# A change to a kernel

A Trainium2 kernel in Tile. Each change is traced through the code before it is run; then its result is given, and at the end why.

## The inputs

From the reference program:

~~~python
D_MODEL = 1024
BATCH = 1
SEQ = 256
DEPTH = 2
RMS_EPS = 1e-6
Q_BLOCK = 128
NEG_INF = -1e30
T5_BUCKETS = 32
T5_MAX_EXACT = T5_BUCKETS // 2
T5_MAX_DISTANCE = 1024
DIFF_HEADS = 4
DIFF_HEAD_DIM = 64
DIFF_QK_WIDTH = DIFF_HEADS * 2 * DIFF_HEAD_DIM
DIFF_V_WIDTH = DIFF_HEADS * 2 * DIFF_HEAD_DIM
MOBA_HEADS = 4
MOBA_HEAD_DIM = 128
MOBA_BLOCK = 256
MOBA_TOPK = 3
MOBA_Q_CHUNK = 32
MOBA_WIDTH = MOBA_HEADS * MOBA_HEAD_DIM
MLA_HEADS = 8
MLA_Q_RANK = 256
MLA_KV_RANK = 128
MLA_NOPE_DIM = 64
MLA_ROPE_DIM = 32
MLA_V_DIM = 64
MLA_WIDTH = MLA_HEADS * MLA_V_DIM
ROPE_THETA = 10000.0
N_BRANCH = 3
BRANCH_WIDTH = 512
N_BIAS_HEADS = DIFF_HEADS + MOBA_HEADS
D_FF = 4 * D_MODEL
IN_SPLITS = (DIFF_QK_WIDTH, DIFF_QK_WIDTH, DIFF_V_WIDTH,
             MOBA_WIDTH, MOBA_WIDTH, MOBA_WIDTH,
             MLA_Q_RANK, MLA_KV_RANK, MLA_ROPE_DIM,
             N_BRANCH * D_MODEL)
IN_OFFSETS = tuple(sum(IN_SPLITS[:i + 1]) for i in range(len(IN_SPLITS) - 1))
def setup_inputs(seed: int = 0) -> dict:
    key = jax.random.key(seed)
    ks = jax.random.split(key, 20)
    def nrm(k, shape, scale):
        return jax.random.normal(k, shape, jnp.float32) * scale
    x = nrm(ks[0], (BATCH, SEQ, D_MODEL), 1.0)
    offsets = jax.random.randint(ks[1], (BATCH, 1), 0, 4096, dtype=jnp.int32)
    positions = offsets + jnp.arange(SEQ, dtype=jnp.int32)[None, :]
    return {
        'x': x,
        'positions': positions,
        'rel_bias': nrm(ks[2], (T5_BUCKETS, N_BIAS_HEADS), 0.5),
        'norm_mix_pre': 1.0 + nrm(ks[3], (DEPTH, D_MODEL), 0.05),
        'norm_mix_post': 1.0 + nrm(ks[4], (DEPTH, D_MODEL), 0.05),
        'norm_mlp_pre': 1.0 + nrm(ks[5], (DEPTH, D_MODEL), 0.05),
        'norm_mlp_post': 1.0 + nrm(ks[6], (DEPTH, D_MODEL), 0.05),
        'w_in': nrm(ks[7], (DEPTH, D_MODEL, D_IN), D_MODEL ** -0.5),
        'diff_lambda': nrm(ks[8], (DEPTH, 4, DIFF_HEAD_DIM), 0.1),
        'diff_subln': 1.0 + nrm(ks[9], (DEPTH, 2 * DIFF_HEAD_DIM), 0.05),
        'mla_q_norm': 1.0 + nrm(ks[10], (DEPTH, MLA_Q_RANK), 0.05),
        'mla_w_uq': nrm(ks[11], (DEPTH, MLA_Q_RANK, MLA_HEADS * (MLA_NOPE_DIM + MLA_ROPE_DIM)), MLA_Q_RANK ** -0.5),
        'mla_kv_norm': 1.0 + nrm(ks[12], (DEPTH, MLA_KV_RANK), 0.05),
        'mla_w_ukv': nrm(ks[13], (DEPTH, MLA_KV_RANK, MLA_HEADS * (MLA_NOPE_DIM + MLA_V_DIM)), MLA_KV_RANK ** -0.5),
        'w_branch': nrm(ks[14], (DEPTH, N_BRANCH, BRANCH_WIDTH, D_MODEL), BRANCH_WIDTH ** -0.5),
        'w_out': nrm(ks[15], (DEPTH, D_MODEL, D_MODEL), D_MODEL ** -0.5),
        'w_up': nrm(ks[16], (DEPTH, D_MODEL, D_FF), D_MODEL ** -0.5),
        'w_down': nrm(ks[17], (DEPTH, D_FF, D_MODEL), D_FF ** -0.5),
    }
def setup_inputs(seed=0):
    import zlib
    import numpy as np
    out = dict(_drawn_inputs(seed))
    spreads = {}
    factors = {'mla_q_norm': 5.9, 'mla_kv_norm': 3.0}
    for name, (base, spread) in spreads.items():
        noise = np.random.default_rng([zlib.crc32(name.encode()), seed]).standard_normal(out[name].shape)
        drawn = base * np.exp(spread * noise) if base else spread * noise
        out[name] = __import__('jax').numpy.asarray(drawn.astype(out[name].dtype))
    for name, factor in factors.items():
        out[name] = (out[name] * factor).astype(out[name].dtype)
    return out
~~~

## The kernel

This version passes the check below.

~~~python
import math
from contextlib import ExitStack
import concourse.bass as bass
import concourse.tile as tile
from concourse import mybir
from concourse.masks import make_identity
from concourse._compat import with_exitstack
F32 = mybir.dt.float32
BF16 = mybir.dt.bfloat16
F32R = mybir.dt.float32r
I32 = mybir.dt.int32
AF = mybir.ActivationFunctionType
OP = mybir.AluOpType
D = 1024
S = 256
DEPTH = 2
KT = D // 128
EPS = 1e-6
NEG = -1e30
D_FF = 4096
OFF = dict(dq=0, dk=512, dv=1024, mq=1536, mk=2048, mv=2560, c=3072, g=3488)
CW = 416
MAGIC = 12582912.0
PI_PARTS = (3.140625, 0.00096893310546875, -1.2814998626708984e-06, 1.979060471057892e-09,
            5.115907697472721e-12)
SIN_COEF = (1.0, -0.1666666716337204, 0.008333330973982811, -0.00019840845197904855,
            2.7524476990947733e-06, -2.3874981991411914e-08)
BUCKET_START = tuple(range(17)) + (21, 27, 35, 46, 59, 77, 99, 128, 166, 216)
@with_exitstack
def trunk(ctx: ExitStack, tc: tile.TileContext, x, positions, rel_bias, norm_mix_pre, norm_mix_post,
          norm_mlp_pre, norm_mlp_post, w_in, diff_lambda, diff_subln, mla_q_norm, mla_w_uq,
          mla_kv_norm, mla_w_ukv, w_branch, w_out, w_up, w_down, onehot, inv_freq, out):
    nc = tc.nc
    PSUM = bass.MemoryType.PSUM
    consts = ctx.enter_context(tc.tile_pool(name="consts", bufs=1))
    raws = ctx.enter_context(tc.tile_pool(name="raws", bufs=5))
    whi = ctx.enter_context(tc.tile_pool(name="whi", bufs=6))
    wlo = ctx.enter_context(tc.tile_pool(name="wlo", bufs=6))
    slab = ctx.enter_context(tc.tile_pool(name="slab", bufs=13))
    souts = ctx.enter_context(tc.tile_pool(name="souts", bufs=6))
    gpool = ctx.enter_context(tc.tile_pool(name="gates", bufs=6))
    work = ctx.enter_context(tc.tile_pool(name="work", bufs=1))
    prep = ctx.enter_context(tc.tile_pool(name="prep", bufs=3))
    small = ctx.enter_context(tc.tile_pool(name="small", bufs=4))
    dram = ctx.enter_context(tc.tile_pool(name="dram", bufs=1, space=bass.MemoryType.DRAM))
    p_acc = ctx.enter_context(tc.tile_pool(name="pacc", bufs=4, space=PSUM))
    p_mm = ctx.enter_context(tc.tile_pool(name="pmm", bufs=2, space=PSUM))
    p_tr = ctx.enter_context(tc.tile_pool(name="ptr", bufs=2, space=PSUM))
    def slab_tile(shape, name):
        return slab.tile(shape, F32, tag="slab", name=name)
    def slab_r(name):
        return slab.tile([128, 2, 2, 256], F32R, tag="slab", name=name)
    def out_r(name):
        return souts.tile([128, 2, 2, 256], F32R, tag="souts", name=name)
    def work_tile(name, tag, n, bufs):
        return work.tile([128, n], F32, tag=tag, name=name, bufs=bufs)
    def prep_tile(name, n=512):
        return prep.tile([128, n], F32, tag="prep", name=name)
    def acc_tile(name):
        return p_acc.tile([128, 512], F32, tag="acc", name=name)
    def mm_tile(name):
        return p_mm.tile([128, 512], F32, tag="mm", name=name)
    def tr_tile(name):
        return p_tr.tile([128, 512], F32, tag="tr", name=name)
    def small_tile(name, n=2, bufs=4):
        return small.tile([128, n], F32, tag=name, name=name, bufs=bufs)
    n_rows = 16 + 16 + 4 + 2 + 2
    rows0 = consts.tile([16, 128], F32, name="rows0")
    rows1 = consts.tile([n_rows - 16, 128], F32, name="rows1")
    nc.scalar.dma_start(rows0, norm_mix_pre.rearrange("l (k p) -> (l k) p", p=128))
    ident = consts.tile([128, 128], F32, name="ident")
    make_identity(nc, ident[:])
    halves = consts.tile([128, 8], F32, name="halves")
    nc.gpsimd.memset(halves, -0.5)
    junk = consts.tile([128, 512], BF16, name="junk")
    nc.scalar.activation(junk[:, :8], halves, AF.Exp)
    x_keep = dram.tile([2, 128, D], F32, name="x_keep")
    def load_x(t, src):
        r = slab_tile([128, D], "x")
        for h in range(2):
            nc.sync.dma_start(r[:, h * 512:(h + 1) * 512], src[:, h * 512:(h + 1) * 512])
        return r
    def more_rows():
        nc.gpsimd.dma_start(rows1[0:16], norm_mlp_pre.rearrange("l (k p) -> (l k) p", p=128))
        nc.gpsimd.dma_start(rows1[16:20], mla_q_norm.rearrange("l (k p) -> (l k) p", p=128))
        nc.gpsimd.dma_start(rows1[20:22], mla_kv_norm)
        nc.gpsimd.dma_start(rows1[22:24], diff_subln)
    cols = consts.tile([128, n_rows], F32, name="cols")
    def setup_cols(rows, at, n):
        p = acc_tile("pcols")
        nc.tensor.transpose(p[:, :n], rows[:], ident[:n, :n])
        nc.vector.tensor_copy(cols[:, at:at + n], p[:, :n])
    def rpow(o, v, n):
        nc.gpsimd.tensor_tensor(o, v, halves[:, :n], op=OP.pow)
    def order_after(i, before):
        tc.add_manual_dep(i.ins, before.ins.name,
                          mybir.DependencyInfo(mybir.DependencyClass.NoSync, mybir.DependencyReason.DATA),
                          reason="issue order of one engine")
    def split(dst_hi, dst_lo, src, quick=False):
        if quick:
            nc.vector.tensor_copy(dst_hi, src)
        else:
            nc.scalar.activation(dst_hi, src, AF.Copy)
        nc.vector.tensor_tensor(dst_lo, src, dst_hi.bitcast(F32), op=OP.subtract)
    def chunk(src, nk, c, name, parts=None, spare=None, quick=False):
        n = nk * c
        raw = raws.tile([128, 1024], F32, tag="raw", name=f"raw_{name}")
        rv = raw[:, :n].rearrange("p (k c) -> p k c", k=nk)
        nc.sync.dma_start(rv, src)
        if spare is None:
            hi = whi.tile([128, 1024], F32R, tag="hi", name=f"hi_{name}")
            lo = wlo.tile([128, 1024], F32R, tag="lo", name=f"lo_{name}")
        else:
            pool, tag = spare
            hi = pool.tile([128, 1024], F32R, tag=tag, name=f"hi_{name}")
            lo = pool.tile([128, 1024], F32R, tag=tag, name=f"lo_{name}")
        if parts is None:
            split(hi[:, :n], lo[:, :n], raw[:, :n], quick)
        else:
            at = 0
            for v in parts(raw):
                m = v.shape[1] * v.shape[2]
                o = [t[:, at:at + m].rearrange("p (a b) -> p a b", a=v.shape[1]) for t in (hi, lo)]
                split(o[0], o[1], v)
                at += m
        return [(hi[:, k * c:(k + 1) * c], lo[:, k * c:(k + 1) * c]) for k in range(nk)]
    def wslice(w2d, k0, nk, c0, c):
        return w2d[k0 * 128:(k0 + nk) * 128, c0:c0 + c].rearrange("(k p) c -> p k c", p=128)
    def load_t(w2d, c0, c, name, kts=KT):
        nk = 1024 // c
        r = []
        for k0 in range(0, kts, nk):
            r += chunk(wslice(w2d, k0, nk, c0, c), nk, c, f"{name}_{k0}")
        return r
    def load_f(w2d, c0, name, kts=KT):
        r = []
        for k0 in range(0, kts, 4):
            r += chunk(wslice(w2d, k0, 4, c0, 256), 4, 256, f"{name}_{k0}")
        return [[(h[:, b * 128:(b + 1) * 128], l[:, b * 128:(b + 1) * 128]) for h, l in r] for b in range(2)]
    def mm3(ps, stat, mov, first, last):
        (sh, sl), (mh, ml) = stat, mov
        i = nc.tensor.matmul(ps, sh, mh, start=first, stop=False)
        nc.tensor.matmul(ps, sh, ml, start=False, stop=False)
        nc.tensor.matmul(ps, sl, mh, start=False, stop=last)
        return i
    def mm_group(ps, stats, movs):
        n = len(stats)
        for i in range(n):
            mm3(ps, stats[i], movs[i], i == 0, i == n - 1)
    def toks(act, t):
        return [(h[:, t * 128:(t + 1) * 128], l[:, t * 128:(t + 1) * 128]) for h, l in act]
    def new_act(name):
        return [slab_r(f"{name}{p}") for p in range(4)]
    def act_views(tiles):
        return [(tiles[k // 2][:, 0, k % 2, :], tiles[k // 2][:, 1, k % 2, :]) for k in range(KT)]
    def transpose_in(tiles, xt, t, wcol):
        for half in range(2):
            p = tr_tile("pin")
            for j in range(4):
                k = half * 4 + j
                tr = nc.tensor.transpose(p[:, j * 128:(j + 1) * 128], xt[:, k * 128:(k + 1) * 128], ident[:])
            f = prep_tile("xt")
            for j in range(4):
                k = half * 4 + j
                ev = nc.scalar.activation(f[:, j * 128:(j + 1) * 128], p[:, j * 128:(j + 1) * 128], AF.Copy,
                                     scale=cols[:, wcol + k:wcol + k + 1])
            for j in range(2):
                h = tiles[half * 2 + j]
                src = f[:, j * 256:(j + 1) * 256].rearrange("p (b s) -> p b s", b=2)
                hi, lo = h[:, 0, :, t * 128:(t + 1) * 128], h[:, 1, :, t * 128:(t + 1) * 128]
                nc.vector.tensor_copy(hi, src)
                nc.vector.tensor_tensor(lo, src, hi.bitcast(F32), op=OP.subtract)
        return tr, ev
    def mean_square(xt, ms, before=None):
        parts = small_tile("msp", 2)
        for h in range(2):
            i = nc.scalar.activation(junk, xt[:, h * 512:(h + 1) * 512], AF.Square, scale=1.0 / 32.0,
                                     accum_out=parts[:, h:h + 1])
            if before is not None:
                order_after(i, before)
        nc.vector.tensor_scalar(ms, parts[:, 0:1], parts[:, 1:2], EPS, op0=OP.add, op1=OP.add)
    def load_post(w, l, before):
        t = slab_tile([128, D], "wpost")
        row = w[l]
        i = nc.scalar.dma_start(t, bass.AP(tensor=row.tensor, offset=row.offset, ap=[[0, 128], [1, D]]))
        order_after(i, before)
        return t
    def post_norm(xt, ps2, wpost, eps_col):
        parts = small_tile("pnp", 2)
        yw = slab_tile([128, D], "yw")
        def weigh(h):
            nc.vector.tensor_tensor(yw[:, h * 512:(h + 1) * 512], ps2[h][:],
                                    wpost[:, h * 512:(h + 1) * 512], op=OP.mult)
        for h in range(2):
            nc.scalar.activation(junk, ps2[h][:], AF.Square, scale=1.0 / 32.0, accum_out=parts[:, h:h + 1])
            if h == 0:
                weigh(0)
        v = small_tile("pnv", 1)
        nc.vector.tensor_scalar(v, parts[:, 0:1], parts[:, 1:2], EPS if eps_col is None else eps_col,
                                op0=OP.add, op1=OP.add)
        q = small_tile("pnq", 1)
        rpow(q, v, 1)
        weigh(1)
        for h in range(2):
            s = slice(h * 512, (h + 1) * 512)
            nc.vector.scalar_tensor_tensor(xt[:, s], yw[:, s], q[:, 0:1], xt[:, s],
                                           op0=OP.mult, op1=OP.add)
    bias = consts.tile([128, 9, 256], F32, name="bias")
    rope_c = consts.tile([128, 2, 32], F32, name="rope_c")
    rope_s = consts.tile([128, 2, 32], F32, name="rope_s")
    lam = consts.tile([128, DEPTH], F32, name="lam")
    subc = consts.tile([128, DEPTH], F32, name="subc")
    def setup_bias():
        oh = prep_tile("oh", 256)[:32]
        nc.gpsimd.dma_start(oh, onehot)
        tab = consts.tile([32, 8], F32, name="tab")
        nc.gpsimd.dma_start(tab, rel_bias)
        p = tr_tile("pbias")
        nc.tensor.matmul(p[:8, :256], tab[:], oh[:], start=True, stop=True)
        cb = prep_tile("cb", 384)[:9]
        nc.gpsimd.memset(cb[:, 0:127], NEG)
        nc.gpsimd.memset(cb[:, 127:384], 0.0)
        nc.vector.tensor_copy(cb[:8, 127:383], p[:8, :256])
        scr = dram.tile([9, 384], F32, name="scr")
        nc.gpsimd.dma_start(scr, cb)
        a = scr[:]
        nc.gpsimd.dma_start(bias, bass.AP(tensor=a.tensor, offset=a.offset,
                                          ap=[[1, 128], [384, 9], [1, 256]]))
    def setup_rope():
        pi = consts.tile([128, 2], I32, name="posi")
        nc.gpsimd.dma_start(pi, positions.rearrange("o (t p) -> p (o t)", p=128))
        fr = consts.tile([128, 16], F32, name="freq")
        nc.gpsimd.dma_start(fr, bass.AP(tensor=inv_freq.tensor, offset=inv_freq.offset, ap=[[0, 128], [1, 16]]))
        pf = consts.tile([128, 2], F32, name="posf")
        nc.vector.tensor_copy(pf, pi)
        def rt(name):
            return consts.tile([128, 64], F32, name=name).rearrange("p (t j f) -> p t j f", t=2, j=2)
        ang, k, z, y, d = rt("ang"), rt("rk"), rt("rz"), rt("ry"), rt("rd")
        V = nc.vector
        for t in range(2):
            for j in range(2):
                V.tensor_scalar(ang[:, t, j, :], fr, pf[:, t:t + 1], None, op0=OP.mult)
        V.tensor_scalar(k[:, :, 0, :], ang[:, :, 0, :], 1.0 / math.pi, MAGIC, op0=OP.mult, op1=OP.add)
        V.tensor_scalar(k[:, :, 1, :], ang[:, :, 1, :], 1.0 / math.pi, 0.5, op0=OP.mult, op1=OP.add)
        V.tensor_scalar(k[:, :, 1, :], k[:, :, 1, :], MAGIC, None, op0=OP.add)
        V.tensor_scalar(k, k, MAGIC, None, op0=OP.subtract)
        V.tensor_scalar(d, k, 0.5, MAGIC, op0=OP.mult, op1=OP.add)
        V.tensor_scalar(d, d, MAGIC, 2.0, op0=OP.subtract, op1=OP.mult)
        V.tensor_tensor(d, k, d, op=OP.subtract)
        V.tensor_tensor(d, d, d, op=OP.mult)
        V.tensor_scalar(d, d, -2.0, 1.0, op0=OP.mult, op1=OP.add)
        V.tensor_scalar(k[:, :, 1, :], k[:, :, 1, :], 0.5, None, op0=OP.subtract)
        for c in PI_PARTS:
            V.scalar_tensor_tensor(ang, k, -c, ang, op0=OP.mult, op1=OP.add)
        V.tensor_tensor(z, ang, ang, op=OP.mult)
        V.tensor_scalar(y, z, SIN_COEF[5], SIN_COEF[4], op0=OP.mult, op1=OP.add)
        for c in SIN_COEF[3::-1]:
            V.tensor_tensor(y, y, z, op=OP.mult)
            V.tensor_scalar(y, y, c, None, op0=OP.add)
        V.tensor_tensor(y, y, ang, op=OP.mult)
        V.tensor_tensor(y, y, d, op=OP.mult)
        V.tensor_copy(rope_c[:, :, 0:16], y[:, :, 1, :])
        V.tensor_copy(rope_c[:, :, 16:32], y[:, :, 1, :])
        V.tensor_scalar(rope_s[:, :, 0:16], y[:, :, 0, :], -1.0, None, op0=OP.mult)
        V.tensor_copy(rope_s[:, :, 16:32], y[:, :, 0, :])
    def setup_lam():
        lv = prep_tile("lamv")
        nc.gpsimd.dma_start(lv, bass.AP(tensor=diff_lambda.tensor, offset=diff_lambda.offset,
                                        ap=[[0, 128], [1, DEPTH * 256]]))
        v4 = lv.rearrange("p (g two d) -> p g two d", two=2, d=64)
        pr = prep_tile("lamp", 256)
        pv = pr.rearrange("p (g d) -> p g d", d=64)
        nc.vector.tensor_tensor(pv, v4[:, :, 0, :], v4[:, :, 1, :], op=OP.mult)
        dots = consts.tile([128, 2 * DEPTH], F32, name="dots")
        nc.vector.tensor_reduce(dots, pv, axis=mybir.AxisListType.X, op=OP.add)
        nc.scalar.activation(dots, dots, AF.Exp)
        for l in range(DEPTH):
            li = 0.8 - 0.6 * math.exp(-0.3 * l)
            nc.vector.tensor_scalar(lam[:, l:l + 1], dots[:, 2 * l:2 * l + 1], dots[:, 2 * l + 1:2 * l + 2], li,
                                    op0=OP.subtract, op1=OP.add)
            nc.vector.tensor_scalar(subc[:, l:l + 1], cols[:, 38 + l:39 + l], -(1.0 - li), None, op0=OP.mult)
    last_exp = [None]
    def softmax(ps, brow):
        e = work_tile("e", "e", 384, 6)
        nm = small_tile("nm", 2, 6)
        sm = small_tile("sm", 2, 6)
        for qt, (c0, c1) in enumerate(((0, 128), (128, 384))):
            row = bias[:, brow, 0:c1 - c0]
            back = bass.AP(tensor=row.tensor, offset=row.offset + c1 - c0 - 1, ap=[row.ap[0], [-1, c1 - c0]])
            nc.vector.tensor_tensor_reduce(out=e[:, c0:c1], in0=ps[:, c0:c1], in1=back,
                                           scale=-1.0, scalar=3e38, op0=OP.add, op1=OP.min,
                                           accum_out=nm[:, qt:qt + 1])
            last_exp[0] = nc.scalar.activation(e[:, c0:c1], e[:, c0:c1], AF.Exp, bias=nm[:, qt:qt + 1],
                                               scale=-1.0, accum_out=sm[:, qt:qt + 1])
        return e, sm
    def scores(q, k):
        ps = acc_tile("sc")
        nc.tensor.matmul(ps[:, 0:128], q[:, 0:128], k[:, 0:128], start=True, stop=True)
        nc.tensor.matmul(ps[:, 128:384], q[:, 128:256], k, start=True, stop=True)
        return ps
    def transpose_p(p):
        ps = tr_tile("ppt")
        for j in range(3):
            nc.tensor.transpose(ps[:, j * 128:(j + 1) * 128], p[:, j * 128:(j + 1) * 128], ident[:])
        pt = work_tile("pt", "pt", 384, 2)
        nc.scalar.activation(pt, ps[:, :384], AF.Copy)
        return pt
    def normalize_p(e, sm):
        rs = small_tile("rs", 2, 6)
        nc.vector.reciprocal(rs, sm)
        nc.vector.tensor_scalar(e[:, 0:128], e[:, 0:128], rs[:, 0:1], None, op0=OP.mult)
        nc.vector.tensor_scalar(e[:, 128:384], e[:, 128:384], rs[:, 1:2], None, op0=OP.mult)
    def av_f(ps, pt, v0, v1):
        nc.tensor.matmul(ps, v0, pt[:, 0:256], start=True, stop=False)
        nc.tensor.matmul(ps[:, 128:256], v1, pt[:, 256:384], start=False, stop=True)
    def load_c(l, k1, n):
        r = []
        for k0 in range(k1, k1 + 2 * n, 2):
            r += chunk(wslice(w_in[l], k0, 2, OFF['c'], CW), 2, CW, f"c{l}_{k0}", quick=l == 0 and k0 < 4)
        return r
    def mixer(l, xs, tiles, wc, before):
        act = act_views(tiles)
        win = w_in[l]
        ms = small_tile("ms", 2, 2)
        rr = small_tile("rr", 2, 2)
        epst = small_tile("epst", 2, 2)
        rb = consts.tile([128, 256], F32, tag="rb", name="rb", bufs=1)
        wc = wc or load_c(l, 0, 4)
        pcs = []
        for t in range(2):
            pc = acc_tile("pc")
            mm_group(pc[:, :CW], toks(act, t), wc)
            pcs.append(pc)
            mean_square(xs[t], ms[:, t:t + 1], before if l == 0 or t else None)
        if l == 0:
            more_rows()
            setup_cols(rows1, 16, n_rows - 16)
        rpow(rr, ms, 2)
        nc.vector.tensor_scalar(epst, ms, EPS, None, op0=OP.mult)
        cq = slab_r("cq")
        ckv = slab_r("ckv")
        rope = work.tile([128, 2, 9, 32], F32, tag="rope", name="rope", bufs=1)
        cns = []
        for t in range(2):
            pc = pcs[t]
            cs = small_tile("cs", 2)
            nc.scalar.activation(junk[:, 0:256], pc[:, 0:256], AF.Square, scale=1.0 / 16.0, accum_out=cs[:, 0:1])
            nc.scalar.activation(junk[:, 256:384], pc[:, 256:384], AF.Square, scale=128.0 ** -0.5,
                                 accum_out=cs[:, 1:2])
            cv = small_tile("cv", 2)
            nc.vector.tensor_scalar(cv, cs, epst[:, t:t + 1], None, op0=OP.add)
            cr = small_tile("cr", 2)
            rpow(cr, cv, 2)
            cn = prep_tile("cn", 384)
            nc.scalar.activation(cn[:, 0:256], pc[:, 0:256], AF.Copy, scale=cr[:, 0:1])
            nc.vector.tensor_scalar(cn[:, 256:384], pc[:, 256:384], cr[:, 1:2], None, op0=OP.mult)
            nc.vector.tensor_scalar(rope[:, t, 8, :], pc[:, 384:416], rr[:, t:t + 1], None, op0=OP.mult)
            cns.append(cn)
        prb = tr_tile("prb")
        for t in range(2):
            nc.tensor.transpose(prb[:, t * 128:(t + 1) * 128], rr[:, t:t + 1].to_broadcast([128, 128]), ident[:])
        nc.vector.tensor_copy(rb, prb[:, :256])
        rb2 = rb[:, None, :].to_broadcast([128, 2, 256])
        def v_proj(off, name):
            w = load_t(win, off, 512, f"{name}{l}")
            v = slab_tile([128, 2, 512], name)
            for t in range(2):
                ps = mm_tile(f"p{name}")
                mm_group(ps[:], toks(act, t), w)
                nc.scalar.activation(v[:, t, :], ps[:], AF.Copy, scale=rr[:, t:t + 1])
            return v
        def qk_proj(off_q, off_k, p, scale, name):
            r = slab_tile([128, 2, 2, 256], f"{name}{p}")
            for j, off in ((0, off_q), (1, off_k)):
                w = load_f(win, off + p * 256, f"{name}{l}{p}{j}")
                ps = mm_tile(f"p{name}")
                for b in range(2):
                    mm_group(ps[:, b * 256:(b + 1) * 256], w[b], act)
                nc.vector.scalar_tensor_tensor(r[:, j], ps.rearrange("p (b s) -> p b s", b=2),
                                               scale if j == 0 else 1.0, rb2, op0=OP.mult, op1=OP.mult)
            return r
        def latents():
            for t in range(2):
                cn = cns[t]
                p = tr_tile("pcn")
                for j in range(3):
                    nc.tensor.transpose(p[:, j * 128:(j + 1) * 128], cn[:, j * 128:(j + 1) * 128], ident[:])
                for j, (dst, b, col) in enumerate(((cq, 0, 32 + 2 * l), (cq, 1, 33 + 2 * l), (ckv, 0, 36 + l))):
                    hi = dst[:, 0, b, t * 128:(t + 1) * 128]
                    lo = dst[:, 1, b, t * 128:(t + 1) * 128]
                    src = p[:, j * 128:(j + 1) * 128]
                    nc.scalar.activation(hi, src, AF.Copy, scale=cols[:, col:col + 1])
                    nc.vector.scalar_tensor_tensor(lo, src, cols[:, col:col + 1], hi.bitcast(F32),
                                                   op0=OP.mult, op1=OP.subtract)
        dv = v_proj(OFF['dv'], "dv")
        dqk = [qk_proj(OFF['dq'], OFF['dk'], p, 0.125, "dqk") for p in range(2)]
        if l == 0:
            setup_bias()
            setup_lam()
            setup_rope()
        latents()
        o_a = []
        for p in range(2):
            ot = out_r(f"oa{p}")
            o_a.append(ot)
            for hh in range(2):
                h = 2 * p + hh
                es, pss = [], []
                for c in range(2):
                    ps = scores(dqk[p][c * 64:(c + 1) * 64, 0, hh, :], dqk[p][c * 64:(c + 1) * 64, 1, hh, :])
                    pss.append(ps)
                    es.append(softmax(ps, h))
                (e1, s1), (e2, s2) = es
                ratio = small_tile("ratio", 2)
                nc.vector.reciprocal(ratio, s2)
                nc.vector.scalar_tensor_tensor(ratio, ratio, lam[:, l:l + 1], s1, op0=OP.mult, op1=OP.mult)
                se = small_tile("se", 2)
                nc.gpsimd.tensor_tensor(se, s1, s1, op=OP.mult)
                nc.gpsimd.tensor_scalar(se, se, EPS, None, op0=OP.mult)
                for qt, sl in ((0, slice(0, 128)), (1, slice(128, 384))):
                    nc.vector.scalar_tensor_tensor(e1[:, sl], e2[:, sl], ratio[:, qt:qt + 1], e1[:, sl],
                                                   op0=OP.mult, op1=OP.subtract)
                pt = transpose_p(e1)
                po = pss[0]
                vs = slice(h * 128, (h + 1) * 128)
                nc.tensor.matmul(po[:, 0:128], pt[:, 0:128], dv[:, 0, vs], start=True, stop=True)
                nc.tensor.matmul(po[:, 128:256], pt[:, 128:256], dv[:, 0, vs], start=True, stop=False)
                nc.tensor.matmul(po[:, 128:256], pt[:, 256:384], dv[:, 1, vs], start=False, stop=True)
                os_ = work_tile("os", "os", 256, 2)
                ss = small_tile("ss", 2)
                for qt in range(2):
                    nc.scalar.activation(os_[:, qt * 128:(qt + 1) * 128], po[:, qt * 128:(qt + 1) * 128], AF.Square,
                                         scale=128.0 ** -0.5, accum_out=ss[:, qt:qt + 1])
                nc.gpsimd.tensor_tensor(ss, ss, se, op=OP.add)
                sr = small_tile("sr", 2)
                rpow(sr, ss, 2)
                for qt in range(2):
                    nc.vector.tensor_scalar(os_[:, qt * 128:(qt + 1) * 128], po[:, qt * 128:(qt + 1) * 128],
                                            sr[:, qt:qt + 1], None, op0=OP.mult)
                pt2 = pss[1]
                for qt in range(2):
                    nc.tensor.transpose(pt2[:, qt * 128:(qt + 1) * 128], os_[:, qt * 128:(qt + 1) * 128], ident[:])
                hi, lo = ot[:, 0, hh, :], ot[:, 1, hh, :]
                nc.scalar.activation(hi, pt2[:, :256], AF.Copy, scale=subc[:, l:l + 1])
                nc.vector.scalar_tensor_tensor(lo, pt2[:, :256], subc[:, l:l + 1], hi.bitcast(F32),
                                               op0=OP.mult, op1=OP.subtract)
        mv = v_proj(OFF['mv'], "mv")
        mqk = [qk_proj(OFF['mq'], OFF['mk'], p, 128.0 ** -0.5, "mqk") for p in range(2)]
        o_b = []
        for p in range(2):
            ot = out_r(f"ob{p}")
            o_b.append(ot)
            for hh in range(2):
                h = 2 * p + hh
                ps = scores(mqk[p][:, 0, hh, :], mqk[p][:, 1, hh, :])
                e, sm = softmax(ps, 4 + h)
                normalize_p(e, sm)
                pt = transpose_p(e)
                vs = slice(h * 128, (h + 1) * 128)
                av_f(ps[:, :256], pt, mv[:, 0, vs], mv[:, 1, vs])
                split_out(ot, hh, ps)
        uq = []
        for k in range(2):
            uq += chunk(mla_w_uq[l][k * 128:(k + 1) * 128, :].rearrange("p (o c) -> p o c", o=1), 1, 768, f"uq{l}{k}",
                        lambda raw: [raw[:, :768].rearrange("p (h c) -> p h c", c=96)[:, :, 0:64],
                                     raw[:, :768].rearrange("p (h c) -> p h c", c=96)[:, :, 64:96]])
        (ukv,) = chunk(mla_w_ukv[l].rearrange("p (o c) -> p o c", o=1), 1, 1024, f"ukv{l}",
                       lambda raw: [raw.rearrange("p (h c) -> p h c", c=128)[:, :, 0:64],
                                    raw.rearrange("p (h c) -> p h c", c=128)[:, :, 64:128]])
        acq = [(cq[:, 0, j, :], cq[:, 1, j, :]) for j in range(2)]
        akv = [(ckv[:, 0, 0, :], ckv[:, 1, 0, :])]
        sc = 96.0 ** -0.5
        lqk = {}
        def sub(pairs, c0, c):
            return [(h[:, c0:c0 + c], lo[:, c0:c0 + c]) for h, lo in pairs]
        prq = mm_tile("prq")
        for t in range(2):
            mm_group(prq[:, t * 256:(t + 1) * 256], toks(acq, t), sub(uq, 512, 256))
        nc.scalar.activation(rope[:, :, 0:8, :], prq.rearrange("p (t h c) -> p t h c", t=2, c=32), AF.Copy)
        rots = []
        for t in range(2):
            ca = rope_c[:, t, None, :].to_broadcast([128, 9, 32])
            s0 = rope_s[:, t, None, 0:16].to_broadcast([128, 9, 16])
            s1 = rope_s[:, t, None, 16:32].to_broadcast([128, 9, 16])
            rot = prep_tile("rot", 288).rearrange("p (h c) -> p h c", c=32)
            rots.append(rot)
            nc.gpsimd.tensor_tensor(rot[:, :, 0:16], rope[:, t, :, 16:32], s0, op=OP.mult)
            nc.gpsimd.tensor_tensor(rot[:, :, 16:32], rope[:, t, :, 0:16], s1, op=OP.mult)
            nc.gpsimd.tensor_tensor(rope[:, t], rope[:, t], ca, op=OP.mult)
            nc.gpsimd.tensor_tensor(rot, rot, rope[:, t], op=OP.add)
        vl = slab_tile([128, 2, 512], "vl")
        for t in range(2):
            pv = mm_tile("pvl")
            mm_group(pv[:], toks(akv, t), sub([ukv], 512, 512))
            nc.scalar.activation(vl[:, t, :], pv[:], AF.Copy)
        prt = tr_tile("prt")
        for t in range(2):
            for g in range(2):
                nc.tensor.transpose(prt[:, g * 256 + t * 128:g * 256 + (t + 1) * 128],
                                    rots[t][:, 4 * g:4 * g + 4, :].rearrange("p h c -> p (h c)"), ident[:])
        prk = tr_tile("prk")
        for t in range(2):
            nc.tensor.transpose(prk[:32, t * 128:(t + 1) * 128], rots[t][:, 8, :], ident[:])
        qr = prep_tile("qr")
        nc.scalar.activation(qr, prt[:], AF.Copy, scale=sc)
        kr = prep_tile("kr", 256)
        nc.vector.tensor_copy(kr[:32], prk[:32, 0:256])
        o_c = []
        for p in range(2):
            g = p
            for par in range(2):
                lqk[g, par] = slab_tile([128, 2, 2, 256], f"lqk{g}{par}")
            pq = mm_tile("pqn")
            for j in range(2):
                mm_group(pq[:, j * 256:(j + 1) * 256], sub(uq, (2 * g + j) * 128, 128), acq)
            pk = mm_tile("pkn")
            for j in range(2):
                mm_group(pk[:, j * 256:(j + 1) * 256], sub([ukv], (2 * g + j) * 128, 128), akv)
            for par in range(2):
                qv = pq[par * 64:(par + 1) * 64].rearrange("p (j s) -> p j s", j=2)
                kv = pk[par * 64:(par + 1) * 64].rearrange("p (j s) -> p j s", j=2)
                nc.scalar.activation(lqk[g, par][0:64, 0], qv, AF.Copy, scale=sc)
                nc.vector.tensor_copy(lqk[g, par][0:64, 1], kv)
            for i in range(4):
                nc.vector.tensor_copy(lqk[g, i % 2][64:96, 0, i // 2, :],
                                      qr[32 * i:32 * i + 32, g * 256:(g + 1) * 256])
            for par in range(2):
                nc.vector.tensor_copy(lqk[g, par][64:96, 1], kr[:32, None, 0:256].to_broadcast([32, 2, 256]))
            ot = out_r(f"oc{p}")
            o_c.append(ot)
            for hh in range(2):
                hs = []
                for par in range(2):
                    qk = lqk[p, par]
                    ps = scores(qk[0:96, 0, hh, :], qk[0:96, 1, hh, :])
                    e, sm = softmax(ps, 8)
                    normalize_p(e, sm)
                    hs.append((4 * p + 2 * hh + par, ps, e))
                po = hs[0][1]
                for par, (h, _, e) in enumerate(hs):
                    pt = transpose_p(e)
                    vs = slice(h * 64, (h + 1) * 64)
                    av_f(po[par * 64:(par + 1) * 64, :256], pt, vl[:, 0, vs], vl[:, 1, vs])
                split_out(ot, hh, po)
        sig_after = last_exp[0]
        branches = [[(o[j // 2][:, 0, j % 2, :], o[j // 2][:, 1, j % 2, :]) for j in range(4)] for o in (o_a, o_b, o_c)]
        gs = {}
        for d in range(4):
            if d % 2 == 0:
                gt2 = [gpool.tile([128, 2, 512], F32, tag="g", name="g") for _ in range(3)]
            for b in range(3):
                w = load_f(win, OFF['g'] + b * D + d * 256, f"g{l}{b}{d}")
                pg = mm_tile("pg")
                for j in range(2):
                    mm_group(pg[:, j * 256:(j + 1) * 256], w[j], act)
                gt = gt2[b][:, d % 2, :]
                nc.vector.tensor_tensor(gt.rearrange("p (b s) -> p b s", b=2), pg.rearrange("p (b s) -> p b s", b=2),
                                        rb2, op=OP.mult)
                gs[b, d] = gt
        mixed = new_act("mixed")
        for d in range(4):
            m = None
            for b in range(3):
                i = nc.scalar.activation(gs[b, d], gs[b, d], AF.Sigmoid)
                order_after(i, sig_after)
                w = load_f(w_branch[l, b], d * 256, f"br{l}{b}{d}", kts=4)
                pb = acc_tile("pb")
                for j in range(2):
                    mm_group(pb[:, j * 256:(j + 1) * 256], w[j], branches[b])
                r = prep_tile("br")
                nc.vector.tensor_tensor(r, pb[:], gs[b, d], op=OP.mult)
                if m is None:
                    m = r
                else:
                    nc.gpsimd.tensor_tensor(m, m, r, op=OP.add)
            mv_ = m.rearrange("p (b s) -> p b s", b=2)
            nc.scalar.activation(mixed[d][:, 0], mv_, AF.Copy)
            nc.vector.tensor_tensor(mixed[d][:, 1], mv_, mixed[d][:, 0].bitcast(F32), op=OP.subtract)
        wpost = load_post(norm_mix_post, l, sig_after)
        mact = act_views(mixed)
        xs = [load_x(t, x[0, t * 128:(t + 1) * 128, :] if l == 0 else x_keep[t]) for t in range(2)]
        return out_proj(l, w_out[l], mact, wpost, xs)
    def split_out(ot, b, po):
        nc.scalar.activation(ot[:, 0, b], po[:, :256], AF.Copy)
        nc.vector.tensor_tensor(ot[:, 1, b], po[:, :256], ot[:, 0, b].bitcast(F32), op=OP.subtract)
    HELD = 5
    def acc_rows(acc, act, w, t, h, first, last):
        wh = (w[0][:, h * 512:(h + 1) * 512], w[1][:, h * 512:(h + 1) * 512])
        return mm3(acc[:], toks([act], t)[0], wh, first, last)
    def finish(accs, held, xs, wpost, eps_cols, nxt, wcol, stored=None):
        for t in range(2):
            for h in range(2):
                for i, (k, w, a) in enumerate(held):
                    m = acc_rows(accs[t][h], a, w, t, h, k == 0, i == len(held) - 1)
                    if t == 1 and h == 1 and i == 0 and nxt is not None:
                        order_after(m, tr)
                if t == 1 and h == 0 and nxt is not None:
                    tr, _ = transpose_in(nxt, xs[0], 0, wcol)
            post_norm(xs[t], accs[t], wpost, eps_cols[t])
            if stored is not None:
                for h in range(2):
                    nc.sync.dma_start(stored[t][:, h * 512:(h + 1) * 512], xs[t][:, h * 512:(h + 1) * 512])
        if nxt is not None:
            return transpose_in(nxt, xs[1], 1, wcol)[1]
    def out_proj(l, w2d, act, wpost, xs):
        tiles = new_act("h2")
        accs = [[acc_tile(f"po{t}{h}") for h in range(2)] for t in range(2)]
        held = []
        for k in range(KT):
            spare = (gpool, "g") if KT - HELD <= k < KT - HELD + 3 else None
            (w,) = chunk(wslice(w2d, k, 1, 0, D), 1, D, f"wo{l}_{k}", spare=spare)
            if k < KT - HELD:
                for t in range(2):
                    for h in range(2):
                        acc_rows(accs[t][h], act[k], w, t, h, k == 0, False)
            else:
                held.append((k, w, act[k]))
        ev = finish(accs, held, xs, wpost, [None, None], tiles, 16 + l * KT)
        return xs, tiles, ev
    def mlp(l, xs, tiles, before):
        act = act_views(tiles)
        ms = small_tile("ms2", 2, 2)
        ep = small_tile("ep", 2, 2)
        GN = D_FF // 512
        wu = w_up[l]
        us = {}
        relus = []
        def up(g):
            us[g] = [out_r(f"u{p}") for p in range(2)]
            if g == 0:
                w = load_t(wu, 0, 512, f"up{l}")
                for t in range(2):
                    ps = mm_tile("pu")
                    mm_group(ps[:], toks(act, t), w)
                    r = prep_tile("r")
                    relus.append(nc.scalar.activation(r, ps[:], AF.Relu))
                    nc.gpsimd.tensor_tensor(r, r, r, op=OP.mult)
                    pt = tr_tile("put")
                    for j in range(4):
                        nc.tensor.transpose(pt[:, j * 128:(j + 1) * 128], r[:, j * 128:(j + 1) * 128], ident[:])
                    for p in range(2):
                        hi = us[g][p][:, 0, :, t * 128:(t + 1) * 128]
                        lo = us[g][p][:, 1, :, t * 128:(t + 1) * 128]
                        src = pt[:, p * 256:(p + 1) * 256].rearrange("p (b s) -> p b s", b=2)
                        nc.scalar.activation(hi, src, AF.Copy)
                        nc.vector.tensor_tensor(lo, src, hi.bitcast(F32), op=OP.subtract)
                    mean_square(xs[t], ms[:, t:t + 1], before if t else None)
                return
            for p in range(2):
                w = load_f(wu, g * 512 + p * 256, f"up{l}{g}{p}")
                ps = mm_tile("pu")
                for j in range(2):
                    mm_group(ps[:, j * 256:(j + 1) * 256], w[j], act)
                r = prep_tile("r")
                nc.scalar.activation(r, ps[:], AF.Relu)
                rv = r.rearrange("p (b s) -> p b s", b=2)
                hi, lo = us[g][p][:, 0], us[g][p][:, 1]
                nc.scalar.activation(hi, rv, AF.Square)
                nc.gpsimd.tensor_tensor(r, r, r, op=OP.mult)
                nc.vector.tensor_tensor(lo, rv, hi.bitcast(F32), op=OP.subtract)
        accs = []
        held = []
        wd = w_down[l]
        def down(g):
            if not accs:
                accs.extend([acc_tile(f"pd{t}{h}") for h in range(2)] for t in range(2))
            for j in range(4):
                k = g * 4 + j
                n = k - (D_FF // 128 - HELD)
                spare = (gpool, "g") if 0 <= n < 3 else (slab, "slab") if n == 3 else None
                (w,) = chunk(wslice(wd, k, 1, 0, D), 1, D, f"wd{l}_{k}", spare=spare)
                a = (us[g][j // 2][:, 0, j % 2, :], us[g][j // 2][:, 1, j % 2, :])
                if n < 0:
                    for t in range(2):
                        for h in range(2):
                            acc_rows(accs[t][h], a, w, t, h, k == 0, False)
                else:
                    held.append((k, w, a))
        up(0)
        nc.vector.tensor_tensor(ep, ms, ms, op=OP.mult)
        nc.vector.tensor_scalar(ep, ep, EPS, None, op0=OP.mult)
        wpost = load_post(norm_mlp_post, l, relus[0])
        for g in range(1, GN):
            up(g)
            down(g - 1)
        down(GN - 1)
        nxt = new_act("h") if l + 1 < DEPTH else None
        stored = ([x_keep[t] for t in range(2)] if l + 1 < DEPTH
                  else [out[0, t * 128:(t + 1) * 128, :] for t in range(2)])
        ev = finish(accs, held, xs, wpost, [ep[:, t:t + 1] for t in range(2)], nxt, (l + 1) * KT, stored)
        return xs, nxt, ev
    xs = [slab_tile([128, D], "x") for _ in range(2)]
    def load_half(t, h):
        nc.sync.dma_start(xs[t][:, h * 512:(h + 1) * 512], x[0, t * 128:(t + 1) * 128, h * 512:(h + 1) * 512])
    load_half(0, 0)
    wc = load_c(0, 0, 1)
    load_half(0, 1)
    wc += load_c(0, 2, 1)
    load_half(1, 0)
    load_half(1, 1)
    wc += load_c(0, 4, 2)
    tiles = new_act("h")
    setup_cols(rows0, 0, 16)
    for t in range(2):
        _, ev = transpose_in(tiles, xs[t], t, 0)
    for l in range(DEPTH):
        xs, tiles, ev = mixer(l, xs, tiles, wc if l == 0 else None, ev)
        xs, tiles, ev = mlp(l, xs, tiles, ev)
_INS = ['x', 'positions', 'rel_bias', 'norm_mix_pre', 'norm_mix_post', 'norm_mlp_pre', 'norm_mlp_post',
        'w_in', 'diff_lambda', 'diff_subln', 'mla_q_norm', 'mla_w_uq', 'mla_kv_norm', 'mla_w_ukv',
        'w_branch', 'w_out', 'w_up', 'w_down']
def kernel(**inputs):
    import numpy as _np
    import concourse.bacc as _bacc
    import concourse.tile as _tile
    from concourse import mybir as _mybir
    from concourse.bass_utils import run_bass_kernel_spmd as _run
    onehot = _np.zeros((32, 256), _np.float32)
    for i in range(256):
        onehot[max(b for b, s in enumerate(BUCKET_START) if s <= i), i] = 1.0
    inv_freq = _np.float32(10000.0) ** (-_np.arange(16, dtype=_np.float32) * _np.float32(2.0) / _np.float32(32.0))
    nc = _bacc.Bacc("TRN2", target_bir_lowering=False, num_devices=1)
    arrays, args = {}, []
    for name in _INS + ['onehot', 'inv_freq']:
        a = {'onehot': onehot, 'inv_freq': inv_freq}.get(name)
        if a is None:
            a = _np.ascontiguousarray(inputs[name])
        arrays[f"in_{name}_dram"] = a
        args.append(nc.dram_tensor(f"in_{name}_dram", a.shape, _mybir.dt.from_np(a.dtype), kind="ExternalInput").ap())
    args.append(nc.dram_tensor("out_0_dram", (1, S, D), F32, kind="ExternalOutput").ap())
    with _tile.TileContext(nc, schedule_with_timeline_sim=True) as tc:
        trunk(tc, *args)
    r = _run(nc, [arrays], core_ids=[0])
    return r.results[0]["out_0_dram"]
~~~

## The check

Each version is built for the chip and then run in the instruction-level simulator with its race detector on. The run must end, and the outputs must be finite and agree with the reference within bounds. A version can fail by a data race, a semaphore race, a deadlock, NaN or inf, wrong values, a read of memory that it has not written, or a refusal by the build. The simulator fills memory that was never written with NaN and refuses most reads of bytes that still belong to an earlier tile. Tile gives a tile its slot at its first write; tiles of one tag take their slots in the order in which the code first writes them, while other ready work may be reordered; a deadlock over slots is found when the kernel is built.

## Change 1, to the kernel above

~~~diff
--- before.py
+++ after.py
@@ -146,13 +146,26 @@
     def mm_group(ps, stats, movs):
         n = len(stats)
         for i in range(n):
-            mm3(ps, stats[i], movs[i], i == 0, i == n - 1)
+            mm3(ps, stats[i][:2], movs[i][:2], i == 0, i == n - 1)
+    def mm_wide(ps, stats, movs):
+        n = len(stats)
+        main = ps[:, 0:256]
+        for i in range(n):
+            (sh, sl), (mh, _, mhl) = stats[i], movs[i]
+            nc.tensor.matmul(ps.rearrange("p (b s) -> p b s", b=2), sh, mhl, start=i == 0, stop=False)
+            nc.tensor.matmul(main, sl, mh, start=False, stop=i == n - 1)
+    def add_wide(o, ps):
+        t = prep_tile("wide", 256)
+        nc.scalar.activation(t, ps[:, 256:512], AF.Copy)
+        nc.vector.tensor_tensor(o, ps[:, 0:256], t, op=OP.add)
     def toks(act, t):
-        return [(h[:, t * 128:(t + 1) * 128], l[:, t * 128:(t + 1) * 128]) for h, l in act]
+        return [(a[0][:, t * 128:(t + 1) * 128], a[1][:, t * 128:(t + 1) * 128]) for a in act]
+    def both(tile, b):
+        return tile[:, 0, b, :], tile[:, 1, b, :], tile[:, :, b, :]
     def new_act(name):
         return [slab_r(f"{name}{p}") for p in range(4)]
     def act_views(tiles):
-        return [(tiles[k // 2][:, 0, k % 2, :], tiles[k // 2][:, 1, k % 2, :]) for k in range(KT)]
+        return [both(tiles[k // 2], k % 2) for k in range(KT)]
     def transpose_in(tiles, xt, t, wcol):
         for half in range(2):
             p = tr_tile("pin")
@@ -373,10 +386,12 @@
             r = slab_tile([128, 2, 2, 256], f"{name}{p}")
             for j, off in ((0, off_q), (1, off_k)):
                 w = load_f(win, off + p * 256, f"{name}{l}{p}{j}")
-                ps = mm_tile(f"p{name}")
+                s = prep_tile("sum")
                 for b in range(2):
-                    mm_group(ps[:, b * 256:(b + 1) * 256], w[b], act)
-                nc.vector.scalar_tensor_tensor(r[:, j], ps.rearrange("p (b s) -> p b s", b=2),
+                    ps = mm_tile(f"p{name}")
+                    mm_wide(ps, w[b], act)
+                    add_wide(s[:, b * 256:(b + 1) * 256], ps)
+                nc.vector.scalar_tensor_tensor(r[:, j], s.rearrange("p (b s) -> p b s", b=2),
                                                scale if j == 0 else 1.0, rb2, op0=OP.mult, op1=OP.mult)
             return r
         def latents():
@@ -648,15 +663,15 @@
                 return
             for p in range(2):
                 w = load_f(wu, g * 512 + p * 256, f"up{l}{g}{p}")
-                ps = mm_tile("pu")
+                r = prep_tile("r")
                 for j in range(2):
-                    mm_group(ps[:, j * 256:(j + 1) * 256], w[j], act)
-                r = prep_tile("r")
-                nc.scalar.activation(r, ps[:], AF.Relu)
+                    ps = mm_tile("pu")
+                    mm_wide(ps, w[j], act)
+                    add_wide(r[:, j * 256:(j + 1) * 256], ps)
+                nc.vector.scalar_tensor_tensor(r, r, 0.0, r, op0=OP.max, op1=OP.mult)
                 rv = r.rearrange("p (b s) -> p b s", b=2)
                 hi, lo = us[g][p][:, 0], us[g][p][:, 1]
-                nc.scalar.activation(hi, rv, AF.Square)
-                nc.gpsimd.tensor_tensor(r, r, r, op=OP.mult)
+                nc.scalar.activation(hi, rv, AF.Copy)
                 nc.vector.tensor_tensor(lo, rv, hi.bitcast(F32), op=OP.subtract)
         accs = []
         held = []
~~~

### Trace

1. The diff, in order.
   - `mm_group` slices its pairs with `[:2]`.
   - New `mm_wide` writes a whole 512-column "mm" bank with `sh` against `mhl`, then adds `sl` times `mh` into columns 0:256.
   - New `add_wide` takes a prep tile "wide" (tag "prep", `bufs=3`), copies columns 256:512 into it and adds columns 0:256 into `o`.
   - `toks` indexes `a[0]`, `a[1]`. New `both` and `act_views` give triples.
   - `qk_proj` takes prep tile "sum", uses one "mm" bank per `b`, and the final scale reads `s`.
   - `up(g>=1)` takes `r` earlier, uses one bank per `j`, squares the ReLU with `scalar_tensor_tensor` on Vector, and `hi` becomes a Copy. The GpSimd multiply goes.

2. Do the triples break a consumer that unpacks two? `mm3` unpacks `stat, mov` as pairs. `mm_group` now cuts both to two. `acc_rows` goes through `toks([act], t)[0]`, which returns pairs from either width. `acq`, `akv`, `branches` and the `a` of `down` are pairs, and reach only `mm_group` or `toks`. `mm_wide` receives `act` from `act_views`, so three names unpack. The shapes of the lists hold.

3. `mm_wide` operands: `tile[:, :, b, :]` on `[128, 2, 2, 256]` is [128, 2, 256] with element steps 512 and 1. It moves 512 columns, the hi half landing in output 0:256 and the lo half in 256:512. The output is 2048 bytes, exactly one bank. Stationary `sh` and the moving operand are both F32R. For i=0, `start` clears the bank and writes 512 columns; the second matmul with `start=False` adds to 0:256. For i=3 both add. For i=7 the second carries `stop`. The Trainium skill's PSUM page says a matmul without `first_mm` adds where the bit is set, and the first wide matmul set all 512 columns. The total is sh·mh + sl·mh in the left half and sh·ml in the right: the same three products as before.

4. `add_wide`: Scalar copies PSUM to SBUF, and Vector reads one PSUM input and one SBUF input. The one-PSUM-tensor limit on Vector is respected. Each accesses the bank after the matmuls under Tile's tracking. `s[:, 0:256]` and `s[:, 256:512]` are both written before the final read. The arithmetic is sound.

5. MLP: `max(r, 0) * r` is relu(r) squared, in place on equal access patterns. `hi` is a rounded copy, `lo` is `rv - hi`. Previously `hi` was Square of relu and `lo` used the squared `r`; the values match. `relus[0]` comes from the `g == 0` branch, which is untouched. Prep order there is wide0, r, wide1, with three slots: wide0 is free once r's first half is written, so two need be live at once. No other prep tile is held across the MLP loop.

6. Which prep tiles are live when `qk_proj` runs? In `mixer`, `cn = prep_tile("cn", 384)` is written for t=0 and t=1 and kept in `cns`. Their last readers are the transposes in `latents()`, which the code calls after `dqk = [...]`. So during `qk_proj` two of the three slots hold cn0 and cn1, unless `latents` is scheduled earlier. The old `qk_proj` used no prep tile; the new one does.

7. First trip, l=0, p=0, j=0, b=0. Prep first writes in code order: cn0, cn1, wide(b=0), sum, wide(b=1), and so on. The Scalar copy gives wide(b=0) the third slot. The next prep first write is `nc.vector.tensor_tensor(o, ps[:, 0:256], t, op=OP.add)` with `o` in `s`. That instruction reads `t`, so wide(b=0) cannot be released before it runs, and it needs a fourth slot to run. Live: cn0, cn1, wide. The sum tile can only get a slot if cn0 or cn1 is released.

8. Can `latents` be pulled ahead to free cn0? Its transposes need `ident`, cn and `p = tr_tile("pcn")`, tag "tr", two slots. First writes of that tag in layer 0 after `prb` are `pbias` (in `setup_bias`), then pcn for t=0, then pcn for t=1. `setup_bias` stands before `latents()` in code when `l == 0`. pcn therefore cannot be first written before pbias is.

9. Can pbias be written? Its matmul reads `oh`, which is `prep_tile("oh", 256)[:32]`, tag "prep", first written by a DMA. In prep order `oh` comes after all the wide and sum tiles of both `qk_proj` calls, the first sum included. So `oh` waits for sum, pbias waits for `oh`, pcn waits for pbias, release of cn0 waits for pcn's transpose, and sum waits for a release. The cycle is closed.

10. Does the same reasoning wrongly condemn the earlier code? There, prep order was cn0, cn1, oh, cb, lamv, lamp. `oh` took the third slot, pbias was written, `oh` was released, and `cb` took its place. After pbias, pcn needed only a tr slot, `prb` being free after its copy to `rb`. So the transposes could move ahead, and cn0 and cn1 be released before `lamp` wanted a slot beside `lamv`. That escape needs `oh` to get a slot, which the new sum tile now blocks.

11. Could another prep holder be what gives way? The earlier tiles, "xt" of `transpose_in`, are fully read by the hi and lo splits and released. Only cn0, cn1 and wide remain, and each has a pending reader. In layer 1, `setup_bias` is absent and pcn follows `prb` directly, so `latents` could move ahead; that does not help layer 0, which comes first.

12. The "mm" tag: two banks, each released after its `add_wide`. Here the first bank is also held by the blocked add, a consequence rather than a cause.

13. Weighing: the matmul regrouping, the operands and the values hold up. The prep slot cycle in layer 0 rests on tag order and three slots, so it exists on every schedule and would be found at build. The forecast is a deadlock over slots.

Verdict before the run: it deadlocks (chance of passing: 4 in 100).

### Result

The version deadlocked.

~~~text
DeadlockException: Deadlock detected!
Tile sum_398 (needed by I-418, InstTensorTensor from kernel.py::160) is waiting for a slot of tag 'prep' of pool 'prep' (bufs=3); all of that tag's slots are held by cn_289, cn_300, wide_416.
Tile pdqk_453 (needed by I-454, InstMatmult from kernel.py::155) is waiting for a slot of tag 'mm' of pool 'pmm' (bufs=2); all of that tag's slots are held by pdqk_399, pdqk_419.
Tile hi_mv0_0_897 (needed by I-899, InstActivation from kernel.py::103) is waiting for a slot of tag 'hi' of pool 'whi' (bufs=6); all of that tag's slots are held by hi_dqk001_0_442, hi_dqk001_4_448, hi_dqk010_0_497, hi_dqk010_4_503, hi_dqk011_0_551, hi_dqk011_4_557.
Tile raw_mqk000_4_979 (needed by I-980, InstDMACopy from kernel.py::109) is waiting for a slot of tag 'raw' of pool 'raws' (bufs=5); all of that tag's slots are held by raw_mqk000_0_973, raw_mv0_0_895, raw_mv0_2_901, raw_mv0_4_907, raw_mv0_6_913.
If the tiles on a line above must be live at the same time, raise bufs= for their tag or give some of them another tag.
  line 746, in kernel: with _tile.TileContext(nc, schedule_with_timeline_sim=True) as tc:
~~~

## Trying a fix

Steps 7 to 9 found this: `sum_398`, needed by I-418, finds `bufs=3` held by `cn_289`, `cn_300` and `wide_416`. `add_wide` can reach its sum without a second prep tile; copying into `o` itself supplies that without more SBUF.

~~~diff
--- before.py
+++ after.py
@@ -156,7 +156,6 @@
             nc.tensor.matmul(main, sl, mh, start=False, stop=i == n - 1)
     def add_wide(o, ps):
-        t = prep_tile("wide", 256)
-        nc.scalar.activation(t, ps[:, 256:512], AF.Copy)
-        nc.vector.tensor_tensor(o, ps[:, 0:256], t, op=OP.add)
+        nc.scalar.activation(o, ps[:, 256:512], AF.Copy)
+        nc.vector.tensor_tensor(o, ps[:, 0:256], o, op=OP.add)
     def toks(act, t):
         return [(a[0][:, t * 128:(t + 1) * 128], a[1][:, t * 128:(t + 1) * 128]) for a in act]
~~~

With cn0 and cn1 live, one sum takes the third prep slot, is read by the final scale and frees it for the next sum and then `oh`. The MLP holds only `r`. The add in place uses equal patterns, one PSUM input and a tracked Scalar-to-Vector dependency. The remaining risk is a fault hidden behind the deadlock, such as the wide matmul's three-dimensional operand or its partial `stop`; `av_f` already stops only part of its output, so a pass is expected. Chance of passing: 90 in 100.

The patched version passed the check.

The run confirms that the cycle is gone and that `mm_wide`, its three-dimensional operand and the squared ReLU pass together; the patched version was not run on a chip. The patch cures the fault. It keeps the regrouped matmuls, giving up only a separate scratch tile. While both cn tiles live, successive sums still share one slot and cannot overlap. The build's message names two other ways out, a larger `bufs=` for the tag or another tag for some of its tiles; neither was run.

## Why change 1 failed

A tile whose first write reads another tile of its tag needs both live at once, beside every tile of the tag whose pending reader cannot run first. The tag must have a slot for each of them. Here the sum and the wide tile of `add_wide`, with the two cn tiles, need four slots and the tag has three. Before the change `qk_proj` took no prep tile, so `oh` could use the third slot and let the cn readers run early. The "hi" and "raw" lines are likely backlog from the same stall.

On a chip. The build stops while the instructions are being ordered, so no program exists and nothing reaches a chip.

The trace in hindsight. Step 7 decided it, and it holds: the slot count at the first add is what the message reports. Steps 8 and 9 closed the way out through "pbias" and `oh`; that part rests on tag order in the code, since the message names neither tile. Step 10 correctly shows why the earlier kernel escaped. The patched version also settles, in the simulator, the doubts of steps 2 to 5 about triples, the wide matmul and the squared ReLU, which it keeps. Step 5's two live tiles belonged to the MLP, where no cn tile waits; the same helper failed in `qk_proj`.

To carry over. When a change adds scratch tiles to a shared tag, count the tiles that must be live at the first write of the result, including ones held for a reader later in the code. Then check whether that reader can run earlier without a tile queued behind the blocked one in any tag.
